# Deferred-work scheduling of the projection filler jobs, and the epsilon term of the attention sub-norm

A Trainium2 kernel in Tile, reviewed for correctness before it was run.

## The reference

~~~python
import math
import jax, jax.numpy as jnp
from jax import lax
import numpy as np
D_MODEL = 1024
BATCH = 1
SEQ = 1024
DEPTH = 1
ATTN_WIDTH = D_MODEL // 2
ATTN_HEAD_DIM = 64
ATTN_QK_DIM = ATTN_HEAD_DIM // 2
ATTN_HEADS = ATTN_WIDTH // ATTN_HEAD_DIM
POOL_WIDTH = D_MODEL // 4
POOL_WINDOWS = (2, 4, 8, 16)
POOL_GROUPS = len(POOL_WINDOWS)
POOL_GROUP_DIM = POOL_WIDTH // POOL_GROUPS
CONV_WIDTH = D_MODEL // 4
CONV_GROUPS = 4
CONV_K = 3
MIX_WIDTH = ATTN_WIDTH + POOL_WIDTH + CONV_WIDTH
IN_WIDTH = 3 * ATTN_WIDTH + POOL_WIDTH + 3 * CONV_WIDTH
D_FF = ((8 * D_MODEL // 3 + 255) // 256) * 256
Q_BLOCK = 128
EPS = 1e-6
kernel_name = "hymba_style_diffattn_pool_shortconv_encoder"
def rmsnorm(x, g):
    xf = x.astype(jnp.float32)
    y = xf * lax.rsqrt(jnp.mean(xf * xf, axis=-1, keepdims=True) + EPS)
    return (y * g.astype(jnp.float32)).astype(x.dtype)
def alibi_slopes(n_heads):
    return jnp.asarray(np.array([2.0 ** (-8.0 * (h + 1) / n_heads) for h in range(n_heads)], dtype=np.float32))
def diff_attention(q, k, v, lam, slopes):
    b_, s_ = q.shape[0], q.shape[1]
    nblk = s_ // Q_BLOCK
    scale = ATTN_QK_DIM ** -0.5
    qb = q.reshape(b_, nblk, Q_BLOCK, ATTN_HEADS, 2, ATTN_QK_DIM).transpose(1, 0, 2, 3, 4, 5)
    kpos = jnp.arange(s_)
    def one_block(args):
        qi, blk = args
        qpos = blk * Q_BLOCK + jnp.arange(Q_BLOCK)
        dist = jnp.abs(qpos[:, None] - kpos[None, :]).astype(jnp.float32)
        bias = -slopes[:, None, None] * dist[None]
        s = jnp.einsum('bqhpd,bkhpd->bphqk', qi, k).astype(jnp.float32) * scale + bias
        p = jax.nn.softmax(s, axis=-1)
        w = p[:, 0] - lam * p[:, 1]
        return jnp.einsum('bhqk,bkhd->bqhd', w.astype(v.dtype), v)
    out = lax.map(one_block, (qb, jnp.arange(nblk)))
    return out.transpose(1, 0, 2, 3, 4).reshape(b_, s_, ATTN_HEADS, ATTN_HEAD_DIM)
def multiscale_pool(u, w_pool, pool_scale):
    b_, s_, _ = u.shape
    uf = u.astype(jnp.float32)
    csum = jnp.concatenate([jnp.zeros((b_, 1, POOL_WIDTH), jnp.float32), jnp.cumsum(uf, axis=1)], axis=1)
    t = jnp.arange(s_)
    pooled = []
    for g, w in enumerate(POOL_WINDOWS):
        cg = csum[..., g * POOL_GROUP_DIM:(g + 1) * POOL_GROUP_DIM]
        lo = jnp.clip(t - w // 2, 0, s_)
        hi = jnp.clip(t + w - w // 2, 0, s_)
        total = jnp.take(cg, hi, axis=1) - jnp.take(cg, lo, axis=1)
        cnt = (hi - lo).astype(jnp.float32)
        pooled.append(total / cnt[None, :, None])
    pooled = jnp.stack(pooled, axis=2)
    diff = pooled - uf.reshape(b_, s_, POOL_GROUPS, POOL_GROUP_DIM)
    mixed = jnp.einsum('bsgc,gcd->bsgd', diff, w_pool.astype(jnp.float32))
    return (mixed.reshape(b_, s_, POOL_WIDTH) * pool_scale.astype(jnp.float32)).astype(u.dtype)
def short_gated_conv(b_gate, c_gate, xh, conv_w):
    u = c_gate * xh
    up = jnp.pad(u, ((0, 0), (1, 1), (0, 0)))
    y = conv_w[0] * up[:, :-2] + conv_w[1] * up[:, 1:-1] + conv_w[2] * up[:, 2:]
    return b_gate * y
def modulate(h, shift, scale):
    return h * (1.0 + scale[:, None, :]) + shift[:, None, :]
def setup_inputs(seed: int = 0) -> dict:
    key = jax.random.key(seed)
    ks = jax.random.split(key, 20)
    f32 = jnp.float32
    n = lambda k, shape, s: jax.random.normal(k, shape, f32) * s
    return {
        "x": n(ks[0], (BATCH, SEQ, D_MODEL), 1.0),
        "c": n(ks[1], (BATCH, D_MODEL), 1.0),
        "w_ada": n(ks[2], (DEPTH, D_MODEL, 6 * D_MODEL), D_MODEL ** -0.5),
        "b_ada": n(ks[3], (DEPTH, 6 * D_MODEL), 0.02),
        "g_mix": 1.0 + n(ks[4], (DEPTH, D_MODEL), 0.1),
        "w_in": n(ks[5], (DEPTH, D_MODEL, IN_WIDTH), D_MODEL ** -0.5),
        "lambda_q1": n(ks[6], (DEPTH, ATTN_QK_DIM), 0.1),
        "lambda_k1": n(ks[7], (DEPTH, ATTN_QK_DIM), 0.1),
        "lambda_q2": n(ks[8], (DEPTH, ATTN_QK_DIM), 0.1),
        "lambda_k2": n(ks[9], (DEPTH, ATTN_QK_DIM), 0.1),
        "g_subln": 1.0 + n(ks[10], (DEPTH, ATTN_WIDTH), 0.1),
        "w_pool": n(ks[11], (DEPTH, POOL_GROUPS, POOL_GROUP_DIM, POOL_GROUP_DIM), POOL_GROUP_DIM ** -0.5),
        "pool_scale": 1.0 + n(ks[12], (DEPTH, POOL_WIDTH), 0.1),
        "conv_w": n(ks[13], (DEPTH, CONV_K, CONV_WIDTH), 0.5),
        "w_out": n(ks[14], (DEPTH, MIX_WIDTH, D_MODEL), MIX_WIDTH ** -0.5),
        "g_ffn": 1.0 + n(ks[15], (DEPTH, D_MODEL), 0.1),
        "w_gate_up": n(ks[16], (DEPTH, D_MODEL, 2 * D_FF), D_MODEL ** -0.5),
        "w_down": n(ks[17], (DEPTH, D_FF, D_MODEL), D_FF ** -0.5),
        "g_final": 1.0 + n(ks[18], (D_MODEL,), 0.1),
    }
def reference(x, c, w_ada, b_ada, g_mix, w_in, lambda_q1, lambda_k1, lambda_q2, lambda_k2,
              g_subln, w_pool, pool_scale, conv_w, w_out, g_ffn, w_gate_up, w_down, g_final):
    b_, s_, _ = x.shape
    slopes = alibi_slopes(ATTN_HEADS)
    c_act = jax.nn.silu(c)
    o_q, o_k, o_v = ATTN_WIDTH, 2 * ATTN_WIDTH, 3 * ATTN_WIDTH
    o_p = o_v + POOL_WIDTH
    o_b, o_c = o_p + CONV_WIDTH, o_p + 2 * CONV_WIDTH
    for l in range(DEPTH):
        mod = c_act @ w_ada[l] + b_ada[l]
        sh1, sc1, gt1, sh2, sc2, gt2 = jnp.split(mod, 6, axis=-1)
        h = modulate(rmsnorm(x, g_mix[l]), sh1, sc1)
        proj = h @ w_in[l]
        q = proj[..., :o_q].reshape(b_, s_, ATTN_HEADS, 2, ATTN_QK_DIM)
        k = proj[..., o_q:o_k].reshape(b_, s_, ATTN_HEADS, 2, ATTN_QK_DIM)
        v = proj[..., o_k:o_v].reshape(b_, s_, ATTN_HEADS, ATTN_HEAD_DIM)
        u_pool = proj[..., o_v:o_p]
        b_gate, c_gate, x_conv = proj[..., o_p:o_b], proj[..., o_b:o_c], proj[..., o_c:]
        lambda_init = 0.8 - 0.6 * math.exp(-0.3 * l)
        lam = (jnp.exp(jnp.sum(lambda_q1[l].astype(jnp.float32) * lambda_k1[l].astype(jnp.float32)))
               - jnp.exp(jnp.sum(lambda_q2[l].astype(jnp.float32) * lambda_k2[l].astype(jnp.float32)))
               + lambda_init)
        attn = diff_attention(q, k, v, lam, slopes)
        attn = rmsnorm(attn, g_subln[l].reshape(ATTN_HEADS, ATTN_HEAD_DIM)) * (1.0 - lambda_init)
        y_a = attn.reshape(b_, s_, ATTN_WIDTH)
        y_b = multiscale_pool(u_pool, w_pool[l], pool_scale[l])
        y_c = short_gated_conv(b_gate, c_gate, x_conv, conv_w[l])
        mixed = jnp.concatenate([y_a, y_b, y_c], axis=-1) @ w_out[l]
        x = x + gt1[:, None, :] * mixed
        h = modulate(rmsnorm(x, g_ffn[l]), sh2, sc2)
        gate, up = jnp.split(h @ w_gate_up[l], 2, axis=-1)
        x = x + gt2[:, None, :] * ((jax.nn.silu(gate) * up) @ w_down[l])
    return rmsnorm(x, g_final)
_drawn_inputs = setup_inputs
def setup_inputs(seed=0):
    import zlib
    import numpy as np
    out = dict(_drawn_inputs(seed))
    spreads = {}
    factors = {'lambda_q1': 8.0, 'lambda_k1': 8.0, 'lambda_q2': 6.15, 'lambda_k2': 8.0}
    for name, (base, spread) in spreads.items():
        noise = np.random.default_rng([zlib.crc32(name.encode()), seed]).standard_normal(out[name].shape)
        drawn = base * np.exp(spread * noise) if base else spread * noise
        out[name] = __import__('jax').numpy.asarray(drawn.astype(out[name].dtype))
    for name, factor in factors.items():
        out[name] = (out[name] * factor).astype(out[name].dtype)
    return out
~~~

## The kernel before

This version passed the check below.

Parts that the change does not touch are left out, as marked.

~~~python
from collections import deque
from contextlib import ExitStack
import concourse.bass as bass
import concourse.tile as tile
from concourse import mybir
from concourse._compat import with_exitstack
F32 = mybir.dt.float32
F32R = mybir.dt.float32r
I32 = mybir.dt.int32
BF16 = mybir.dt.bfloat16
AF = mybir.ActivationFunctionType
ALU = mybir.AluOpType
AX = mybir.AxisListType
PSUM = bass.MemoryType.PSUM
DRAM = bass.MemoryType.DRAM
P = 128
S = 1024
D = 1024
NK = D // P
NH = 8
DQ = 32
DV = 64
DFF = 2816
NF = DFF // P
EPS = 1e-6
LAMBDA_INIT = 0.8 - 0.6
QSCALE = DQ ** -0.5
WINDOWS = (2, 4, 8, 16)
NB = 24
PRIO_START, PRIO_SCORE, PRIO_TAIL, PRIO_LOAD, PRIO_DONE = 50, 70, 75, 0, 0
PRE_STEPS, FILL_END, OUT_AT = 14, 59, 63
MM_US, AV_US, GEMV_US = 0.232, 3.8, 1.3
# ... lines 33 to 39 left out
):
# ... lines 41 to 45 left out
    const = ctx.enter_context(tc.tile_pool(name="const", bufs=1))
    dram = ctx.enter_context(tc.tile_pool(name="dram", bufs=1, space=DRAM))
    wst = ctx.enter_context(tc.tile_pool(name="wst", bufs=2))
    small = ctx.enter_context(tc.tile_pool(name="small", bufs=4))
    qk_dram = {(a, j): dram.tile([2, P, S], F32R, name=f"{a}_dram{j}") for a in "qk" for j in range(4)}
    x1_dram = dram.tile([8, P, D], F32, name="x1_dram")
    gt_dram = dram.tile([2, D], F32, name="gt_dram")
    t_dram = dram.tile([3, P, 4, S // 2], F32, name="t_dram")
    a_dram = dram.tile([7, NF // 2, P, S // 2], F32, name="a_dram")
    y_dram = dram.tile([NK, P, S], F32, name="y_dram")
    est = ExitStack()
    early = est.enter_context(tc.tile_pool(name="early", bufs=1))
    ist = ExitStack()
    init = ist.enter_context(tc.tile_pool(name="init", bufs=1))
    NV = 84
    vcol = const.tile([P, NV], F32, name="vcol")
    nc.sync.dma_start(vcol, vecs)
    tab = const.tile([P, P + 34], F32, name="tab")
# ... lines 64 to 66 left out
    ones = const.tile([P, 1], F32, name="ones")
    nc.vector.memset(ones, 1.0)
    cz = early.tile([P, 8, 32], F32, name="cz")
    nc.vector.memset(cz, 0.0)
    cact = init.tile([P, 8], F32, name="cact")
    nc.scalar.activation(cact, vcol[:, 76:84], AF.Silu)
    nc.vector.tensor_copy(cz[:, :, 0], cact)
    modc = const.tile([P, 48], F32, name="modc")
    amul = const.tile([P, 2, NK], F32, name="amul")
    gs8 = early.tile([P, 4], F32, name="gs8")
    neglam = early.tile([P, 1], F32, name="neglam")
    psM = ctx.enter_context(tc.tile_pool(name="psM", bufs=2, space=PSUM))
    psS = est.enter_context(tc.tile_pool(name="psS", bufs=2, space=PSUM))
    psT = est.enter_context(tc.tile_pool(name="psT", bufs=2, space=PSUM))
    hst = ExitStack()
    hpool = hst.enter_context(tc.tile_pool(name="hpool", bufs=1, side="right"))
    hh = [hpool.tile([P, S], F32R, tag=f"hh{k}", name=f"hh{k}") for k in range(NK)]
    hl = [hpool.tile([P, S], F32R, tag=f"hl{k}", name=f"hl{k}") for k in range(NK)]
    def inv_sqrt(dst, v, eng):
        n = v.shape[1]
        i = small.tile([P, 8], I32, tag="ni", name="ni")[:, :n]
        t = small.tile([P, 8], F32, tag="nt", name="nt")[:, :n]
        nc.vector.tensor_scalar(i, v.bitcast(I32), 1, None, op0=ALU.arith_shift_right)
        nc.vector.tensor_scalar(dst.bitcast(I32), i, -1.0, float(0x5F3759DF), op0=ALU.mult, op1=ALU.add)
        for _ in range(3):
# ... lines 92 to 99 left out
    RS = float(2 ** 26)
    def inv_rms(dst, s, b):
        w = small.tile([P, 4], F32, tag="nw", name="nw")
# ... lines 103 to 105 left out
        ts(v, s, RS / D, b, op0=ALU.mult, op1=ALU.add)
        ts(i, v.bitcast(I32), 1, None, op0=ALU.arith_shift_right)
        ts(dst.bitcast(I32), i, -1.0, float(0x5F3759DF), op0=ALU.mult, op1=ALU.add)
        ts(nv, v, -1.0, None, op0=ALU.mult)
        for c in (3.0, 12.0, 768.0):
            ts(h, dst, dst, nv, op0=ALU.mult, op1=ALU.mult)
# ... lines 112 to 117 left out
    def mod_cols(rows, n, pool, tag):
        pc = pool.tile([P, 512], F32, tag=tag, name="pc")
# ... lines 120 to 124 left out
    def prep(src, hi_eng, lo_eng, pool=wst, bufs=2):
        raw = pool.tile([P, NK, P], F32, tag="raw", name="raw", bufs=bufs)
        nc.sync.dma_start(raw, src)
        hi = pool.tile([P, NK, P], F32R, tag="hi", name="whi", bufs=bufs)
        lo = pool.tile([P, NK, P], F32R, tag="lo", name="wlo", bufs=bufs)
# ... lines 130 to 136 left out
    pq = psS.tile([P, S], F32, tag="S", name="pq")
    pk = psS.tile([P, S], F32, tag="S", name="pk")
    with ExitStack() as st:
        sx = st.enter_context(tc.tile_pool(name="sx", bufs=1))
        sw = st.enter_context(tc.tile_pool(name="sw", bufs=2))
        xt, wad = [], {}
        def load_x(u):
            for t in range(4 * u, 4 * u + 4, 2):
                a = sw.tile([P, 2, D], F32, tag="wada", name="x2", bufs=9)
                for i in range(2):
                    nc.sync.dma_start(a[:, i], x[(t + i) * P:(t + i + 1) * P, :])
                    xt.append(a[:, i])
        def load_ada(q):
            for n in (q, 4 + q):
                wad[n] = sw.tile([P, 8, 256], F32, tag="wada", name="wada", bufs=9)
# ... lines 152 to 155 left out
        load_ada(0)
        w0.append(prep(w_in[4], nc.scalar, nc.vector))
        for q in range(1, 4):
            load_ada(q)
        lamv = init.tile([P, 4, DQ], F32, name="lamv")
        nc.sync.dma_start(lamv.rearrange("p a b -> p (a b)"), lams4.to_broadcast([P, 4 * DQ]))
        nc.vector.tensor_scalar(gs8, vcol[:, 64:68], 1.0 - LAMBDA_INIT, None, op0=ALU.mult)
        ss = sx.tile([P, 8], F32, name="ss")
        rs = sx.tile([P, 8], F32, name="rs")
        rs2 = sx.tile([P, 8], F32, name="rs2")
        xT = sx.tile([P, NK, S], F32, name="xT")
        rb = sx.tile([P, S], F32, name="rb")
        sq1 = sx.tile([P, P], F32, name="sq1")
        nc.gpsimd.memset(sq1, 1.0)
        dgs = {}
        def x_tile(t):
            nc.scalar.activation(rb, xt[t], AF.Square, accum_out=ss[:, t:t + 1])
            for g, (pool, tag) in enumerate(((psM, "mm"), (psT, "pt"))):
                pt = pool.tile([P, 512], F32, tag=tag, name="ptx")
# ... lines 175 to 177 left out
                src = pt.rearrange("p (k n) -> p k n", n=P)
                if g == 0 and t % 2 == 0:
                    nc.scalar.copy(dst, src)
                else:
                    nc.vector.tensor_copy(dst, src)
        def r_half(u):
            sl = slice(4 * u, 4 * u + 4)
            nc.vector.tensor_scalar(rs[:, sl], ss[:, sl], 1.0 / D, EPS, op0=ALU.mult, op1=ALU.add)
            inv_sqrt(rs2[:, sl], rs[:, sl], nc.vector)
            for t in range(4 * u, 4 * u + 4):
                dg = dgs[t] = sw.tile([P, P], F32, tag="dg", name="dg", bufs=4)
                nc.vector.tensor_scalar(dg, ident, rs2[:, t:t + 1], None, op0=ALU.mult)
        def r_rows(u):
            pr = psT.tile([P, 512], F32, tag="pt", name="pr")
# ... lines 192 to 198 left out
        def gemv(q):
            pgs[q] = pt = psT.tile([P, 512], F32, tag="pt", name="pg")
# ... lines 201 to 205 left out
        def mod_fin(q):
            rows = sw.tile([P, 512], F32, tag="rows", name="rows", bufs=1)
            nc.scalar.copy(rows, pgs[q])
            pc = psT.tile([P, 512], F32, tag="pt", name="pc")
# ... lines 210 to 216 left out
        def first_mm(q, u):
            hs = slice(u * 512, u * 512 + 512)
            for k in (2 * q, 2 * q + 1):
                xk = xT[:, k, hs]
                if u and k < 4:
                    scale_x(k, u, nc.vector)
                nc.vector.tensor_scalar(xk, xk, amul[:, 0, k:k + 1], modc[:, k:k + 1], op0=ALU.mult, op1=ALU.add)
                nc.scalar.copy(hh[k][:, hs], xk)
                nc.vector.tensor_tensor(hl[k][:, hs], xk, f(hh[k][:, hs]), op=ALU.subtract)
            for (hi, lo), ps in zip(w0, (pq[:, hs], pk[:, hs])):
                for k in (2 * q, 2 * q + 1):
                    for i, (wt, b) in enumerate(((hi, hh), (lo, hh), (hi, hl))):
                        nc.tensor.matmul(ps, wt[:, k, :], b[k][:, hs],
                                         start=(k == 0 and i == 0), stop=(k == NK - 1 and i == 2))
        for t in range(4):
            x_tile(t)
# ... lines 233 to 238 left out
        for k in range(NK):
            scale_x(k, 0, nc.gpsimd)
        r_half(1)
        def hi(fn, *a):
# ... lines 243 to 248 left out
        for k in range(4, 8):
            scale_x(k, 1, nc.gpsimd)
        gemv(1)
        first_mm(0, 1)
# ... lines 253 to 263 left out
        lamp = init.tile([P, 2, DQ], F32, name="lamp")
        nc.vector.tensor_tensor(lamp[:, 0, :], lamv[:, 0, :], lamv[:, 1, :], op=ALU.mult)
        nc.vector.tensor_tensor(lamp[:, 1, :], lamv[:, 2, :], lamv[:, 3, :], op=ALU.mult)
        lams = init.tile([P, 2], F32, name="lams")
        nc.vector.tensor_reduce(lams, lamp, axis=AX.X, op=ALU.add)
        lame = init.tile([P, 2], F32, name="lame")
        nc.scalar.activation(lame, lams, AF.Exp)
        nc.vector.tensor_tensor(neglam, lame[:, 1:2], lame[:, 0:1], op=ALU.subtract)
        nc.vector.tensor_scalar(neglam, neglam, -LAMBDA_INIT, None, op0=ALU.add)
    ist.close()
    ap = est.enter_context(tc.tile_pool(name="ap", bufs=1))
    diag = ap.tile([P, NH, P], BF16, name="diag")
    ident_bf = ap.tile([P, P], BF16, name="ident_bf")
    nc.gpsimd.dma_start(diag, k_diag)
    nc.vector.tensor_copy(ident_bf, ident)
    sst = ExitStack()
    sp_ = sst.enter_context(tc.tile_pool(name="sp", bufs=1, side="right"))
    def proj_steps(w, done):
        hi, lo = w
        pp = []
        for half in range(2):
            pp.append(psM.tile([P, 512], F32, tag="mm", name=f"pp{half}"))
            hs = slice(half * 512, half * 512 + 512)
            for k in range(NK):
                for i, (a, b) in enumerate(((hi, hh), (lo, hh), (hi, hl))):
                    nc.tensor.matmul(pp[half], a[:, k, :], b[k][:, hs],
                                     start=(k == 0 and i == 0), stop=(k == NK - 1 and i == 2))
                if k % 2 == 1:
                    yield 6 * MM_US
        return done(pp)
    stacks, spilled = {}, set()
    def spill(pair, which, parts, scale):
        th = sp_.tile([P, S], F32R, tag="pU", name="qkh", bufs=1)
        tl = sp_.tile([P, S], F32R, tag="pA", name="qkl", bufs=1)
# ... lines 298 to 305 left out
    def load_stack(h, which):
        tt = ap.tile([P, 2, S], F32R, tag="st" + which, name="st" + which, bufs=2)
        src = qk_dram[(which, h // 2)]
        r0 = 64 * (h % 2)
        nc.gpsimd.dma_start(tt[96:96 + NB], (k_qb[h] if which == "q" else k_kb)
                            .unsqueeze(1).to_broadcast([NB, 2, S]))
        for i, part in enumerate((0, 0, 1) if which == "q" else (0, 1, 0)):
            nc.gpsimd.dma_start(tt[i * 32:(i + 1) * 32],
                                src[part, r0:r0 + 64, :].rearrange("(p r) n -> r p n", p=2))
        stacks[(which, h)] = tt
    vnat = {}
    def vdone(pair):
        def fn(pp):
            vT = sp_.tile([P, S], F32, tag="pB", name="vT", bufs=1)
            for u in range(2):
                nc.scalar.copy(vT[:, u * 512:(u + 1) * 512], pp[u])
            def late():
                vn = ap.tile([P, NK, P], F32, tag="vn", name="vn", bufs=2)
                for u in range(2):
                    pt = psM.tile([P, 512], F32, tag="mm", name="ptv")
# ... lines 326 to 329 left out
                vnat[pair] = vn
            return late
        return fn
    def ystore(idx, ap_, lo=0, n=S):
        nc.sync.dma_start(y_dram[idx, :, lo:lo + n], ap_)
    def pooldone(ci):
        def fn(pp):
            W = 1040
            U = sp_.tile([P, W], F32, tag="pU", name="pU", bufs=1)
            A = sp_.tile([P, W], F32, tag="pA", name="pA", bufs=1)
            B = sp_.tile([P, W], F32, tag="pB", name="pB", bufs=1)
            nc.gpsimd.memset(U[:, 0:8], 0.0)
            nc.gpsimd.memset(U[:, 1032:1040], 0.0)
            for u in range(2):
                nc.scalar.copy(U[:, 8 + u * 512:8 + (u + 1) * 512], pp[u])
            g = nc.gpsimd
            g.tensor_tensor(A[:, 1:1039], U[:, 0:1038], U[:, 1:1039], op=ALU.add)
            if ci == 0:
# ... lines 348 to 353 left out
                for e0, c0 in ((8, 1), (1024, 9)):
                    g.tensor_tensor(T[pr, e0:e0 + 8], T[pr, e0:e0 + 8], cnt[pr, ci, c0:c0 + 8], op=ALU.mult)
                    g.tensor_tensor(U[pr, e0:e0 + 8], T[pr, e0:e0 + 8], U[pr, e0:e0 + 8], op=ALU.subtract)
                nc.vector.scalar_tensor_tensor(U[pr, 16:1024], T[pr, 16:1024], cnt[pr, ci, 0:1], U[pr, 16:1024],
                                       op0=ALU.mult, op1=ALU.subtract)
            wp = sp_.tile([P, P], F32, tag="wp", name="wp", bufs=1)
            nc.gpsimd.memset(wp, 0.0)
            nc.sync.dma_start(wp[0:64, 0:64], w_pool[2 * ci])
            nc.sync.dma_start(wp[64:P, 64:P], w_pool[2 * ci + 1])
            def late():
                for u in range(2):
                    pt = psM.tile([P, 512], F32, tag="mm", name="ptp")
                    nc.tensor.matmul(pt, wp, U[:, 8 + u * 512:8 + (u + 1) * 512], start=True, stop=True)
                    ys = ap.tile([P, 512], F32, tag="ysf", name="ys", bufs=1)
                    nc.scalar.activation(ys, pt, AF.Copy, scale=vcol[:, 68 + ci:69 + ci])
                    ystore(4 + ci, ys, u * 512, 512)
            late.at = 5
            return late
        return fn
    cv = {}
    def conv_c(ci):
        def fn(pp):
            cs = sp_.tile([P, S], F32, tag="pA", name="cs", bufs=1)
            for u in range(2):
                nc.scalar.copy(cs[:, u * 512:(u + 1) * 512], pp[u])
            cv["c"] = cs
        return fn
    def conv_x(ci):
        def fn(pp):
            U = sp_.tile([P, 1026], F32, tag="pU", name="cU", bufs=1)
            nc.gpsimd.memset(U[:, 0:1], 0.0)
            nc.gpsimd.memset(U[:, 1025:1026], 0.0)
            for u in range(2):
                nc.vector.tensor_tensor(U[:, 1 + u * 512:1 + (u + 1) * 512], pp[u],
                                        cv["c"][:, u * 512:(u + 1) * 512], op=ALU.mult)
            t = sp_.tile([P, S], F32, tag="pB", name="ct", bufs=1)
# ... lines 390 to 395 left out
    def conv_b(ci):
        def fn(pp):
            for u in range(2):
                ys = ap.tile([P, 512], F32, tag="ysf", name="ysc", bufs=1)
# ... lines 400 to 403 left out
    def ada_steps(n, u, wt):
        pt = psM.tile([P, 512], F32, tag="mm", name="pga")
# ... lines 406 to 410 left out
        if u == 0:
            ada_rows[n] = sp_.tile([P, 512], F32, tag="rows", name="rows2", bufs=1)
            nc.scalar.copy(ada_rows[n], pt)
            return None
        rows = ada_rows[n]
        nc.vector.tensor_tensor(rows, rows, pt, op=ALU.add)
        def late():
            if 6 <= n < 10:
                mod_cols(rows, n, psM, "mm")
            else:
                pb = psM.tile([P, 512], F32, tag="mm", name="pb")
                nc.tensor.matmul(pb[0:1, :], ones, rows, start=True, stop=True)
                r1 = ap.tile([P, 512], F32, tag="ysf", name="row1", bufs=1)
                nc.scalar.copy(r1[0:1, :], pb[0:1, :])
                nc.sync.dma_start(gt_dram[n // 6:n // 6 + 1, (n % 2) * 512:(n % 2) * 512 + 512], r1[0:1, :])
        return late
    def ada_load(n, u):
        wt = sp_.tile([P, 4, 512], F32, tag="wad", name="wada2", bufs=1)
# ... lines 429 to 431 left out
    def qk(u, p):
        h, qb = u // 8, u % 8
        if qb % 4 == 0 and p == 0:
            ctxs[u // 4] = {"zt": small.tile([P, 2, 4], F32, tag="zt", name="zt"), "dt": []}
        zt = ctxs[u // 4]["zt"]
        slot = qb % 4
        Q, K = stacks[("q", h)], stacks[("k", h)]
        qs = slice(qb * P, (qb + 1) * P)
        sp = psS.tile([P, S], F32, tag="S", name="sp")
# ... lines 441 to 445 left out
        nm = small.tile([P, 1], F32, tag="nm", name="nm")
        nc.vector.tensor_reduce(nm, sp, axis=AX.X, op=ALU.max, negate=True)
        e = ap.tile([P, S], F32, tag="E", name="E", bufs=5)
        nc.scalar.activation(e, sp, AF.Exp, bias=nm, accum_out=zt[:, p, slot:slot + 1])
        ctxs[u // 4].setdefault(slot, []).append(e)
    def combine_e(u):
        cx = ctxs[u // 4]
        slot = u % 4
        zt, E = cx["zt"], cx[slot]
        r = small.tile([P, 1], F32, tag="r", name="r")
        nc.vector.reciprocal(r, zt[:, 1, slot:slot + 1])
        nr = small.tile([P, 1], F32, tag="nr", name="nr")
        nc.vector.scalar_tensor_tensor(nr, zt[:, 0, slot:slot + 1], neglam, r, op0=ALU.mult, op1=ALU.mult)
        nc.vector.scalar_tensor_tensor(E[0], E[1], nr, E[0], op0=ALU.mult, op1=ALU.add)
    def transpose_e(u, g):
        cx = ctxs[u // 4]
        slot = u % 4
        E = cx[slot]
        if slot % 2 == 0 and g == 0:
            cx["dt"].append(ap.tile([P, NK, 256], F32, tag="dt", name="dt", bufs=2))
        dt = cx["dt"][-1]
        pt = psT.tile([P, 512], F32, tag="pt", name="ptd")
# ... lines 468 to 472 left out
    def tail_av(w):
# ... lines 474 to 477 left out
        po = psT.tile([P, 512], F32, tag="pt", name="po")
# ... lines 479 to 483 left out
        oT = ap.tile([P, 256], F32, tag="oT", name="oT", bufs=2)
        nc.scalar.copy(oT, po[:, :256])
        cx["oT"] = oT
    def tail_norm(w):
        h = w // 2
        cx = ctxs[w]
        zt, oT = cx["zt"], cx["oT"]
        pn = psT.tile([P, 512], F32, tag="pt", name="pn")
        for j in range(2):
            nc.tensor.transpose(pn[:, j * P:(j + 1) * P], oT[:, j * P:(j + 1) * P], ident)
        o4 = ap.tile([P, 4, DV], F32, tag="o4", name="o4", bufs=2)
        nc.scalar.copy(o4.rearrange("p (s j) d -> p s j d", s=2),
                       pn[:, :256].rearrange("p (j s d) -> p s j d", j=2, s=2))
        sq = ap.tile([P, 4, DV], F32, tag="sq", name="sq", bufs=1)
        nc.vector.tensor_tensor(sq, o4, o4, op=ALU.mult)
        ms = small.tile([P, 4], F32, tag="ms", name="ms")
        nc.vector.tensor_reduce(ms, sq, axis=AX.X, op=ALU.add)
        z2 = small.tile([P, 4], F32, tag="z2", name="z2")
        nc.gpsimd.tensor_tensor(z2, zt[:, 0, :], zt[:, 0, :], op=ALU.mult)
        nc.gpsimd.tensor_scalar(z2, z2, EPS, None, op0=ALU.mult)
        vv = small.tile([P, 4], F32, tag="vv", name="vv")
        nc.vector.scalar_tensor_tensor(vv, ms, 1.0 / DV, z2, op0=ALU.mult, op1=ALU.add)
        rr = small.tile([P, 4], F32, tag="rr", name="rr")
        inv_sqrt(rr, vv, nc.vector)
        key = (h // 2, w % 2)
        if key not in yn:
            yn[key] = ap.tile([P, 4, P], F32, tag="yn", name="yn", bufs=2)
        c0 = (h % 2) * DV
        nc.vector.tensor_tensor(yn[key][:, :, c0:c0 + DV], o4,
                                rr.unsqueeze(2).to_broadcast([P, 4, DV]), op=ALU.mult)
    def tail_y(w):
        h = w // 2
        if h % 2 == 0:
            return
        pair, win = h // 2, w % 2
        yt = yn[(pair, win)]
        py = psT.tile([P, 512], F32, tag="pt", name="py")
        for b in range(4):
            nc.tensor.transpose(py[:, b * P:(b + 1) * P], yt[:, b, :], ident)
        ys = ap.tile([P, 512], F32, tag="ysa", name="ysa", bufs=1)
# ... lines 524 to 535 left out
    def gate_bc(r, gt):
        n = 2 + 3 * r
        m = wst.tile([P, D], F32, tag="lo", name="m_bc")
# ... lines 539 to 543 left out
    for j in range(1, 4):
        jobs.append(job(j, lambda pp, j=j: spill(j, "q", pp, QSCALE)))
        jobs.append(job(4 + j, lambda pp, j=j: spill(j, "k", pp, 1.0)))
        jobs.append(job(8 + j, vdone(j)))
        if j < 3:
            jobs.append(job(11 + j, pooldone(j - 1)))
    for ci in range(2):
        jobs.append(job(16 + ci, conv_c(ci)))
        jobs.append(job(18 + ci, conv_x(ci)))
        jobs.append(job(14 + ci, conv_b(ci)))
    n_proj = len(jobs)
    halves = [ada_job(n, u) for n in range(4, 12) for u in range(2)]
    first = n_proj - len(halves)
    jobs = deque(y for i, x in enumerate(jobs) for y in ([x] if i < first else [x, halves[i - first]]))
    woh, wol = [], []
    def wo_load(k):
        raw = wst.tile([P, D], F32, tag=("raw", "hi", "lo")[k % 3], name="wor")
        nc.sync.dma_start(raw, w_out[k * P:(k + 1) * P, :])
        woh.append(hpool.tile([P, D], F32R, tag=f"hh{k}", name=f"woh{k}"))
        wol.append(hpool.tile([P, D], F32R, tag=f"hl{k}", name=f"wol{k}"))
        nc.scalar.copy(woh[k], raw)
        nc.vector.tensor_tensor(wol[k], raw, f(woh[k]), op=ALU.subtract)
    fill_us = n_proj * 48 * MM_US + len(halves) * GEMV_US + 15 * AV_US
    state = {"cur": None, "next": None, "late": None}
    prog = [0.0]
    def feed():
        if state["next"] is None and jobs:
            load, gen = jobs.popleft()
            state["next"] = gen(load())
    def step():
        if state["cur"] is None:
            feed()
            state["cur"], state["next"] = state["next"], None
            state["n"] = 0
            if state["cur"] is None:
                if state["late"]:
                    state["late"]()
                    state["late"] = None
                    return True
                return False
            feed()
        try:
            prog[0] += next(state["cur"])
            state["n"] += 1
            if state["late"] and state["n"] == getattr(state["late"], "at", 3):
                state["late"]()
                state["late"] = None
        except StopIteration as e:
            state["cur"] = None
            if state["late"]:
                state["late"]()
            state["late"] = e.value
        return True
    x1t = {}
    def out_steps(t, pool, bufs, xpool=None):
        ts_ = slice(t * P, (t + 1) * P)
        yr = pool.tile([P, NK, P], F32, tag="yr", name="yr", bufs=1)
        nc.sync.dma_start(yr, y_dram[:, :, ts_].rearrange("k p n -> p k n"))
        ys = []
        for a in (0, 4):
            yh = pool.tile([P, 4, P], F32R, tag=f"yh{a}", name="yh", bufs=bufs)
            yl = pool.tile([P, 4, P], F32R, tag=f"yl{a}", name="yl", bufs=bufs)
            nc.scalar.copy(yh, yr[:, a:a + 4])
            nc.vector.tensor_tensor(yl, yr[:, a:a + 4], f(yh), op=ALU.subtract)
            ys.append((yh, yl))
        xt = xpool.tile([P, D], F32, name="xe") if xpool else opA.tile([P, D], F32, tag="xt", name="xt", bufs=2)
        nc.sync.dma_start(xt, x[ts_, :])
        for u in range(2):
            us = slice(u * 512, (u + 1) * 512)
            po = psM.tile([P, 512], F32, tag="mm", name="po")
            for k in range(NK):
                yh, yl = ys[k // 4]
                for i, (a, b) in enumerate(((yh, woh), (yl, woh), (yh, wol))):
                    nc.tensor.matmul(po, a[:, k % 4, :], b[k][:, us], start=(k == 0 and i == 0),
                                     stop=(k == NK - 1 and i == 2))
            nc.vector.tensor_tensor(po, po, gt1[:, us], op=ALU.mult)
            nc.vector.tensor_tensor(xt[:, us], xt[:, us], po, op=ALU.add)
# ... lines 621 to 631 left out
    NU = NH * 8
# ... lines 633 to 635 left out
    def pump(c):
        goal = base + (fill_us - base) * c / FILL_END
        while prog[0] < goal and step():
            pass
    order_pe = ExitStack()
    order_pe.enter_context(tc.manual_schedule(engines={mybir.EngineType.PE}))
    outs = []
    for u in range(NU + 4):
        b = u - 1
        live = u < NU
        if live:
            h = u // 8
            if u % 8 == 0 and h + 1 < NH:
                while ("k", (h + 1) // 2) not in spilled:
                    step()
                load_stack(h + 1, "q")
                load_stack(h + 1, "k")
            with tc.high_priority(PRIO_SCORE):
                qk(u, 0)
        with tc.high_priority(PRIO_SCORE):
            if 0 <= b < NU:
                combine_e(b)
        pump(u + 0.25)
        with tc.high_priority(PRIO_TAIL):
            if b % 4 == 0 and b >= 4 and b // 4 <= 2 * NH:
                tail_av(b // 4 - 1)
                prog[0] += AV_US
        if live:
            pump(u + 0.5)
            with tc.high_priority(PRIO_SCORE):
                qk(u, 1)
            pump(u + 0.75)
        if not jobs and state["cur"] is None and live and not woh:
            if state["late"]:
                step()
            for k in range(NK):
                wo_load(k)
        if outs:
            next(outs[0], None)
        with tc.high_priority(PRIO_SCORE):
            if 0 <= b < NU:
                transpose_e(b, 0)
        with tc.high_priority(PRIO_TAIL):
            if b % 4 == 1 and b >= 5:
                tail_norm(b // 4 - 1)
            if b % 4 == 2 and b >= 6:
                tail_y(b // 4 - 1)
        pump(u + 1)
        with tc.high_priority(PRIO_SCORE):
            if 0 <= b < NU:
                transpose_e(b, 1)
        if u == OUT_AT:
            while step():
                pass
            sst.close()
            opA = hst.enter_context(tc.tile_pool(name="opA", bufs=1, side="right"))
            gt1 = gate_bc(0, opA.tile([P, D], F32, tag="gt1", name="gt1"))
            outs = [out_steps(0, opA, 1), out_steps(1, opA, 1)]
        elif outs and u % 2 == 1:
            for _ in outs.pop(0):
                pass
    order_pe.close()
    est.close()
    H = S // 2
    fst = ExitStack()
    fp = fst.enter_context(tc.tile_pool(name="fp", bufs=1))
    psB = ctx.enter_context(tc.tile_pool(name="psB", bufs=1, space=PSUM))
    bm = {n: [fp.tile([P, 4, H], F32R, name=f"{n}{x}") for x in "hl"] for n in ("b11", "b21", "b22", "t1")}
# ... lines 704 to 706 left out
    def bank():
        return psB.tile([P, H], F32, tag="g", name="g", bufs=6)
    wt, bk = {}, {}
    def w_raw(fi, up):
        raw = (gq if up else wst).tile([P, NK, P], F32, tag="raw", name="raw", bufs=1 if up else 2)
        nc.sync.dma_start(raw, w_gate_up[NF * up + fi])
        return raw
    def w_pair(pool, th, tl, raw, n=NK, bufs=2):
        hi = pool.tile([P, n, P], F32R, tag=th, name=th, bufs=bufs)
        lo = pool.tile([P, n, P], F32R, tag=tl, name=tl, bufs=bufs)
# ... lines 717 to 723 left out
    def w_s12(fi):
        w = wt[fi]
        g, u = w["g"], w["u"]
        a = gr.tile([P, NK, P], F32, tag="sr", name="s12", bufs=2)
        nc.gpsimd.tensor_tensor(a[:, 0:4], u[:, 0:4], u[:, 4:8], op=ALU.add)
        nc.vector.tensor_tensor(a[:, 4:8], a[:, 0:4], g[:, 0:4], op=ALU.subtract)
        w["s2"] = a[:, 4:8]
        w["s12"] = w_pair(gr, "h2", "l2", a)
    def w_s34(fi):
        w = wt[fi]
        g, u = w["g"], w["u"]
        b = gr.tile([P, NK, P], F32, tag="sr", name="s34", bufs=2)
        nc.gpsimd.tensor_tensor(b[:, 0:4], g[:, 0:4], u[:, 0:4], op=ALU.subtract)
        nc.vector.tensor_tensor(b[:, 4:8], g[:, 4:8], w["s2"], op=ALU.subtract)
        w["s34"] = w_pair(gq, "h3", "l3", b, bufs=1)
# ... lines 739 to 741 left out
    def prod(ps, w, k0, b, first, last, cs=slice(0, H)):
        hi, lo = w
        bh, bl = bm[b]
        for k in range(4):
            for i, (x, y) in enumerate(((hi, bh), (lo, bh), (hi, bl))):
                nc.tensor.matmul(ps[:, cs], x[:, k0 + k, :], y[:, k, cs],
                                 start=(first and k == 0 and i == 0), stop=(last and k == 3 and i == 2))
    def full(w, k0, b):
        ps = bank()
        prod(ps, w, k0, b, True, True)
        return ps
    with ExitStack() as st:
        op = st.enter_context(tc.tile_pool(name="op", bufs=1))
# ... lines 755 to 758 left out
        def norm2(t):
            xt = x1t[t]
            s2 = small.tile([P, 2], F32, tag="s2", name="s2")
# ... lines 762 to 767 left out
            else:
                xh = op.tile([P, D], F32, tag="xh", name="xh", bufs=1)
                nc.scalar.activation(xh, xt, AF.Square, accum_out=s2[:, 0:1])
            r2 = small.tile([P, 1], F32, tag="r2", name="r2")
            inv_rms(r2, s2[:, 0:1], RS * EPS)
            nc.vector.tensor_scalar(xh, xt, r2, None, op0=ALU.mult)
            xhat[t] = xh
        def transpose2(t):
            xh = xhat[t]
            ht = op.tile([P, NK, P], F32, tag="ht", name="ht", bufs=3)
            for u in range(2):
                pt = psM.tile([P, H], F32, tag="mm", name="pth") if t == 7 else bank()
# ... lines 780 to 782 left out
                for b in range(4):
                    k = 4 * u + b
                    if u and t in (3, 7):
                        nc.vector.tensor_scalar(ht[:, k, :], pt[:, b * P:(b + 1) * P], amul[:, 1, k:k + 1],
                                                modc[:, 24 + k:25 + k], op0=ALU.mult, op1=ALU.add)
# ... lines 788 to 797 left out
        def combine(j):
# ... lines 799 to 801 left out
            t1, t2, t3, t4 = (op.tile([P, 4, P], F32, tag=f"t{i}", name=f"t{i}", bufs=1) for i in range(1, 5))
            ge = nc.vector if j == 3 else nc.gpsimd
            ge.tensor_tensor(t1, b12, b11, op=ALU.subtract)
            for n, raw in (("t1", t1), ("b22", b22)):
                split(bm[n][0][:, :, cs], bm[n][1][:, :, cs], raw)
            nc.vector.tensor_tensor(t2, b22, t1, op=ALU.subtract)
            nc.gpsimd.tensor_tensor(t3, b22, b12, op=ALU.subtract)
            nc.gpsimd.tensor_tensor(t4, b21, t2, op=ALU.subtract)
            for i, raw in enumerate((t2, t3, t4)):
                if j < 3:
# ... lines 812 to 828 left out
        gr = ctx.enter_context(tc.tile_pool(name="gr", bufs=1, side="right"))
        gst = ExitStack()
        gq = gst.enter_context(tc.tile_pool(name="gq", bufs=1, side="right"))
        gt2 = gr.tile([P, D], F32, name="gt2")
        w_up(0)
        part = slice(0, 3 * P)
        for n in ("t2", "t3", "t4"):
            bm[n] = [gq.tile([P, 4, H], F32R, name=f"{n}{x}") for x in "hl"]
# ... lines 837 to 855 left out
    gp = fst.enter_context(tc.tile_pool(name="gp", bufs=1))
    ev = {}
    def tmp(n):
        return gp.tile([P, H], F32, tag=n, name=n)
    def add(d, a, b, op=ALU.add):
        nc.vector.tensor_tensor(d, a, b, op=op)
    def add_p(d, a, b, op=ALU.add):
        nc.gpsimd.tensor_tensor(d, a, b, op=op)
    def s1(fi, ps=None):
        w = wt[fi]
        e = ev[fi] = {n: tmp(n) for n in ("t0", "c11", "x", "p5")}
# ... lines 867 to 870 left out
    def s2(fi):
        w, e = wt[fi], ev[fi]
        act = gp.tile([P, S], F32, tag="act", name="act", bufs=2)
# ... lines 874 to 892 left out
        ss = gp.tile([P, 3, H], F32, tag="ss", name="ss")
# ... lines 894 to 896 left out
        add_p(a21, a11, a21, ALU.subtract)
        nc.gpsimd.dma_start(a_dram[3:6, m].rearrange("s p n -> p s n"), ss)
        nc.gpsimd.dma_start(a_dram[6, m], a21)
    w_a22(0)
    for fi in range(NF):
# ... lines 902 to 916 left out
    NM = NF // 2
    wd = w_down.rearrange("(m two p) n -> two p m n", two=2, p=P)
    B, late = {}, deque()
    def a_in(i, m, n):
        if i:
            raw = B["rq"].tile([P, 2, H], F32, tag="araw", name="araw", bufs=3)[:, :n]
        else:
            raw = gr.tile([P, 2, H], F32, tag="sr", name="araw", bufs=2)[:, :n]
        B["in"] = nc.sync.dma_start(raw, a_dram[i, m:m + n].rearrange("m p n -> p m n"))
        return raw
    def pair(pool, th, tl, raw, n):
        if n < 2:
            hi, lo = (B["rq"].tile([P, 1, H], F32R, tag="1" + t, name="s" + t) for t in (th, tl))
        else:
            hi, lo = (pool.tile([P, 2, H], F32R, tag=t, name="s" + t, bufs=2) for t in (th, tl))
# ... lines 932 to 937 left out
    def down_mm(acc, t, i, a, b, first, last):
        (ah, al), (dh, dl) = a, b
        ts_ = slice(t * P, (t + 1) * P)
        for c, (x, y) in enumerate(((ah, dh), (al, dh), (ah, dl))):
            nc.tensor.matmul(acc, x[:, i, ts_], y[:, i], start=first and c == 0, stop=last and c == 2)
    ms = [(m, min(2, NM - m)) for m in range(0, NM, 2)]
    def down(ai, get, acc, done=None, nt=0):
        held = []
        for m, n in ms:
# ... lines 947 to 949 left out
            left = (NM - m + 1) // 2
            for _ in range(-(-len(late) // left)):
                late.popleft()()
            if m + 2 * nt >= NM:
                held.append((m, n, ops))
                continue
            for i in range(n):
# ... lines 957 to 964 left out
    def banks(lo):
        if lo:
            return [psM.tile([P, H], F32, tag="mm", name="acc") for _ in range(2)] + [bank(), bank()]
        return [bank() for _ in range(4)]
    def open_blocks():
        fst.close()
        rp = ctx.enter_context(tc.tile_pool(name="rp", bufs=1))
        rq = B["rq"] = ctx.enter_context(tc.tile_pool(name="rq", bufs=1, side="right"))
        for n in ("11", "21"):
            B[n] = rp.tile([P, NM, H], F32, name="b" + n)
        rp = ctx.enter_context(tc.tile_pool(name="rp2", bufs=1))
        B["22"] = rp.tile([P, NM, H], F32, name="b22")
        B["12"] = rq.tile([P, NM, H], F32, name="b12")
        B["ca"] = rp.tile([P, 4, D], F32, name="ca")
        B["u"] = rq.tile([P, 4, H], F32, name="u")
        B["g"] = rp.tile([P, D], F32, name="gfin")
        B["sq"] = rq.tile([P, H], F32, name="sq")
        B["ssq"] = rq.tile([P, 8, 2], F32, name="ssq")
# ... lines 983 to 997 left out
    def pre_21(m, n):
        b_load(blk("21", m, n), 1, 0, m, n, nc.gpsimd)
    def pre_22(m, n):
        b_load(blk("22", m, n), 1, 1, m, n, nc.gpsimd)
    def pre_12(m, n):
        b_load(blk("12", m, n), 0, 1, m, n, nc.gpsimd)
        if m < 2:
            b_load(blk("11", m, n), 0, 0, m, n, nc.gpsimd)
        (add_p if m % 4 == 2 else add)(blk("12", m, n), blk("12", m, n), blk("11", m, n), ALU.subtract)
    def chain(get, *pres):
# ... lines 1008 to 1013 left out
    def get_11(m, n):
        if m == 2:
            open_blocks()
        if m < 2:
            raw = wst.tile([P, 2, H], F32, tag="raw", name="rawd")[:, :n]
# ... lines 1019 to 1033 left out
    def after(fn, acc):
        for t in range(4):
            late.append(lambda t=t: fn(t, acc[t]))
    def ev1(t, acc):
        nc.scalar.copy(us[:, t], acc)
# ... lines 1039 to 1042 left out
    def ev6(t, acc):
        xr = B["rq"].tile([P, D], F32, tag="xr", name="xr", bufs=2)
# ... lines 1045 to 1049 left out
    def square(c, t, u):
        nc.scalar.activation(B["sq"], c[:, u * H:(u + 1) * H], AF.Square, accum_out=ssq[:, t, u:u + 1])
        if u:
            nc.vector.tensor_scalar(ssq[:, t, 1:2], ssq[:, t, 1:2], RS / D, RS * EPS, op0=ALU.mult, op1=ALU.add)
    def finish(c, t):
        r2 = small.tile([P, 2], F32, tag="r3", name="r3")
# ... lines 1056 to 1096 left out
_OUTS = [((1, 1024, 1024), 'float32')]
# ... lines 1098 to 1120 left out
def _constants():
# ... lines 1122 to 1124 left out
    slopes = np.array([2.0 ** (-8.0 * (h + 1) / NH) for h in range(NH)], dtype=np.float64)
    d = np.abs(np.arange(P)[:, None] - np.arange(P)[None, :])
    diag = (-slopes[None, :, None] * d[:, None, :]).astype(np.float32)
    kb = np.zeros((NB, S), np.float32)
    qb = np.zeros((NH, NB, S), np.float32)
# ... lines 1130 to 1152 left out
def kernel(**inputs):
# ... lines 1154 to 1160 left out
    for name, a in _arrays(inputs).items():
        arrays[f"in_{name}_dram"] = a
        args.append(nc.dram_tensor(f"in_{name}_dram", a.shape, _mybir.dt.from_np(a.dtype), kind="ExternalInput").ap())
    for i, (shape, dtype) in enumerate(_OUTS):
        dt = _mybir.dt.from_np(_np.dtype(dtype))
        args.append(nc.dram_tensor(f"out_{i}_dram", shape, dt, kind="ExternalOutput").ap())
# ... lines 1167 to 1171 left out
~~~

## The change

The deferred half of a filler job, such as the V transposes or the pool matmul, used to be flushed when the next job ended, even when that job was only a short modulation GEMV. The change keeps a queue of deferred closures, each with its own countdown of filler steps that runs across jobs. The pool closure waits eight steps, so that its GpSimd chain can finish before the tensor engine needs the result. The `EPS * z^2` term of the attention norm becomes one Vector instruction in place of two GpSimd instructions.

~~~diff
--- before.py
+++ after.py
@@ -366,9 +366,9 @@
                     nc.tensor.matmul(pt, wp, U[:, 8 + u * 512:8 + (u + 1) * 512], start=True, stop=True)
                     ys = ap.tile([P, 512], F32, tag="ysf", name="ys", bufs=1)
                     nc.scalar.activation(ys, pt, AF.Copy, scale=vcol[:, 68 + ci:69 + ci])
                     ystore(4 + ci, ys, u * 512, 512)
-            late.at = 5
+            late.at = 8
             return late
         return fn
     cv = {}
     def conv_c(ci):
@@ -498,10 +498,9 @@
         nc.vector.tensor_tensor(sq, o4, o4, op=ALU.mult)
         ms = small.tile([P, 4], F32, tag="ms", name="ms")
         nc.vector.tensor_reduce(ms, sq, axis=AX.X, op=ALU.add)
         z2 = small.tile([P, 4], F32, tag="z2", name="z2")
-        nc.gpsimd.tensor_tensor(z2, zt[:, 0, :], zt[:, 0, :], op=ALU.mult)
-        nc.gpsimd.tensor_scalar(z2, z2, EPS, None, op0=ALU.mult)
+        nc.vector.scalar_tensor_tensor(z2, zt[:, 0, :], EPS, zt[:, 0, :], op0=ALU.mult, op1=ALU.mult)
         vv = small.tile([P, 4], F32, tag="vv", name="vv")
         nc.vector.scalar_tensor_tensor(vv, ms, 1.0 / DV, z2, op0=ALU.mult, op1=ALU.add)
         rr = small.tile([P, 4], F32, tag="rr", name="rr")
         inv_sqrt(rr, vv, nc.vector)
@@ -563,9 +562,9 @@
         wol.append(hpool.tile([P, D], F32R, tag=f"hl{k}", name=f"wol{k}"))
         nc.scalar.copy(woh[k], raw)
         nc.vector.tensor_tensor(wol[k], raw, f(woh[k]), op=ALU.subtract)
     fill_us = n_proj * 48 * MM_US + len(halves) * GEMV_US + 15 * AV_US
-    state = {"cur": None, "next": None, "late": None}
+    state = {"cur": None, "next": None, "late": deque()}
     prog = [0.0]
     def feed():
         if state["next"] is None and jobs:
             load, gen = jobs.popleft()
@@ -573,27 +572,25 @@
     def step():
         if state["cur"] is None:
             feed()
             state["cur"], state["next"] = state["next"], None
-            state["n"] = 0
             if state["cur"] is None:
                 if state["late"]:
-                    state["late"]()
-                    state["late"] = None
+                    state["late"].popleft()[1]()
                     return True
                 return False
             feed()
         try:
             prog[0] += next(state["cur"])
-            state["n"] += 1
-            if state["late"] and state["n"] == getattr(state["late"], "at", 3):
-                state["late"]()
-                state["late"] = None
+            for x in list(state["late"]):
+                x[0] -= 1
+                if x[0] == 0:
+                    state["late"].remove(x)
+                    x[1]()
         except StopIteration as e:
             state["cur"] = None
-            if state["late"]:
-                state["late"]()
-            state["late"] = e.value
+            if e.value:
+                state["late"].append([getattr(e.value, "at", 3), e.value])
         return True
     x1t = {}
     def out_steps(t, pool, bufs, xpool=None):
         ts_ = slice(t * P, (t + 1) * P)
@@ -665,9 +662,9 @@
             with tc.high_priority(PRIO_SCORE):
                 qk(u, 1)
             pump(u + 0.75)
         if not jobs and state["cur"] is None and live and not woh:
-            if state["late"]:
+            while state["late"]:
                 step()
             for k in range(NK):
                 wo_load(k)
         if outs:
~~~

## The check

The check is the build for the chip, then a run in the instruction-level simulator with its race detector on. The run must end, and the outputs must be finite and agree with the reference within bounds. The ways it can end:

A. it passes
B. a data race: two accesses to the same memory (SBUF, PSUM or DRAM) that nothing orders, a PSUM bank conflict among them
C. a semaphore race: a wait that different increments can meet, or an increment or clear that is not ordered with a wait and can change what the wait sees
D. deadlock or hang: instructions wait on each other for ever, whether the build finds the cycle, the simulator stops, or the run times out
E. NaN or inf turns up in an output or on the way
F. wrong values: finite, but they differ from the reference by more than the check allows
G. a read of memory that was never written or still holds another tile's data, or an access out of bounds
H. the build refuses the kernel: no space, an operand or instruction that the hardware rules do not allow, or a check of the builder such as low-precision accumulation
I. the chip stops the program with an error

## The review, before the run

**Sub-norm.** `scalar_tensor_tensor(z2, zt[:, 0, :], EPS, zt[:, 0, :], mult, mult)` computes (z·EPS)·z on [P, 4] fp32. That equals the old product up to rounding. Both reads sit in the same SBUF partitions, and Tile orders them after the Exp accumulators. Safe.

**Queue mechanics.** `for x in list(state["late"])` iterates over a copy, so removing an entry is safe. Each entry fires once, because it is removed at zero or popped when idle. `while state["late"]: step()` ends: with no current or next job each step pops one entry, and otherwise a job advances. Safe.

**Job order.** The 16 halves follow the last 16 projection jobs, so each pool job is followed by an ada half and then by the next q job. Example: pool0, ada(5,0), q2, ada(5,1).

**V closure (3 steps).** After v1 come ada(4,1) and then pool0. With one yield per ada half it fires at pool0's step 2. Only `pp0` is live in `psM` then, so one of the two slots rotates for `ptv`. `vT` (tag `pB`) is read before pool0's `B` is traced. Safe.

**Ada closure (3 steps).** It fires at step 3 of the following projection, in half 0. It reads `rows` before the next u == 0 half takes that tag's single slot. Safe.

**Pool closure (8 steps).** This place deserves the least trust.
- Before the change it fired at ada(5,0)'s StopIteration, before q2 had allocated anything in `psM`.
- `ada_steps` has its yields in omitted lines. `fill_us` budgets `len(halves) * GEMV_US`, which points to one yield per half.
- The countdown is then 8→7 in ada(5,0), with no decrement on StopIteration. q2's yields bring it 6, 5, 4, 3 (half 0) and 2, 1, 0 (half 1), so it fires at q2's seventh yield.

By then q2 has written `pp[0]` in full and `pp[1]` through k = 5. `psM` is `bufs=2`, and both tiles carry tag `mm`, so both slots are occupied. The closure now needs a third: `pt = psM.tile([P, 512], F32, tag="mm", name="ptp")`, first written by `nc.tensor.matmul(pt, wp, U[...])`.

What could free a slot:
- `pp[0]` and `pp[1]` are released only after q2's `spill` has read them.
- `spill` evacuates them into `th = sp_.tile([P, S], F32R, tag="pU", name="qkh", bufs=1)`.
- The only `pU` slot belongs to the pool's `U` until its last reader has finished.
- The last readers of `U` are the closure's two matmuls, and those are waiting for the `psM` slot.

The cycle is: `ptp` waits for `pp[0]`'s slot, which waits for the `th` write, which waits for `U`'s release, which waits for the `ptp` matmul. Reordering on ScalarE cannot break it, because the copy of `pp[0]` has no destination. PE is also under `tc.manual_schedule`, so `pp[1]`'s k = 6 and 7 matmuls stay behind the blocked one. pool1, ada(7,0), q3 repeats the pattern. A slot cycle of this kind is reported when Tile schedules the kernel, before any simulation.

Two or three yields per ada half would still land in half 1 (q2's sixth or fifth yield). With four, the closure would fire at q2's fourth yield with only `pp[0]` live, and it would build. That is the main way this forecast could be wrong.

**Other outcomes.** Tile derives semaphores and same-slot ordering from the accesses, so moving the closure does not create a race. Had it fired in time, it would read the correct `U` and `wp` before their tags are reused, so wrong or stale values are unlikely. No new operand form is illegal, and no SBUF is added.

Chances: A 0.17, B 0.01, C 0.01, D 0.77, E 0.005, F 0.01, G 0.01, H 0.01, I 0.005.

Forecast: D

## The result

The version deadlocked.

~~~text
DeadlockException: Deadlock detected!
Tile wp_2502 (needed by I-2503, InstMemset from kernel.py::360) is waiting for a slot of tag 'wp' (without tag= or offset=, a tile's tag is its name) of pool 'sp' (bufs=1); all of that tag's slots are held by wp_1513.
Tile stq_1878 (needed by I-1879, InstDMACopy from kernel.py::310) is waiting for a slot of tag 'stq' (without tag= or offset=, a tile's tag is its name) of pool 'ap' (bufs=2); all of that tag's slots are held by stq_1299, stq_790.
Tile stk_1883 (needed by I-1884, InstDMACopy from kernel.py::310) is waiting for a slot of tag 'stk' (without tag= or offset=, a tile's tag is its name) of pool 'ap' (bufs=2); all of that tag's slots are held by stk_1304, stk_795.
Tile wada2_1798 (needed by I-1799, InstDMACopy from kernel.py::429) is waiting for a slot of tag 'wad' of pool 'sp' (bufs=1); all of that tag's slots are held by wada2_1551.
Tile whi_2023 (needed by I-2025, InstTensorCopy from kernel.py::132) is waiting for a slot of tag 'hi' of pool 'wst' (bufs=2); all of that tag's slots are held by whi_1519, whi_1752.
Tile qkh_1742 (needed by I-1744, InstActivation from kernel.py::300) is waiting for a slot of tag 'pU' of pool 'sp' (bufs=1); all of that tag's slots are held by pU_1494.
Tile ptp_1665 (needed by I-1666, InstMatmult from kernel.py::366) is waiting for a slot of tag 'mm' of pool 'psM' (bufs=2); all of that tag's slots are held by pp0_1553, pp1_1613.
Tile raw_2506 (needed by I-2507, InstDMACopy from kernel.py::127) is waiting for a slot of tag 'raw' (without tag= or offset=, a tile's tag is its name) of pool 'wst' (bufs=2); all of that tag's slots are held by raw_2021, raw_2228.
If the tiles on a line above must be live at the same time, raise bufs= for their tag or give some of them another tag.
  line 1164, in kernel: with _tile.TileContext(nc) as tc:
~~~

## Why

The fault is the new firing point of the pool closure. It comes from `late.at = 8` together with the countdown queue in `step()`. The queue no longer has the old flush in the `StopIteration` branch, `if state["late"]:` / `state["late"]()`.

**Job order.** The 16 halves follow the last 16 of the appended projection jobs. Counted back from the end, pool0 is followed by ada(5,0) and then q2. `pooldone` is created only for ci 0 and 1. So `wp_1513` (holder) and `wp_2502` (waiter) belong to pool0 and pool1, and the stall follows pool0.

**Firing point.** The closure is queued at pool0's `StopIteration` with a count of 8. Each yield of ada(5,0) and of q2 takes one off. A half of a projection yields four times, so `pp1` is allocated on q2's fifth resumption. The tool shows `pp0_1553` and `pp1_1613` holding both `mm` slots when `ptp_1665` asks for one. The closure therefore fired at q2's fifth to eighth yield, and ada(5,0) yielded at most three times. Its yields are in omitted lines, so the exact number is not settled.

**Cycle, in code order.** The order is `pU_1494` (pool0's `U`), `pp0_1553`, `pp1_1613`, `ptp_1665`, and last `qkh_1742`, the destination in q2's `spill`.
- `ptp` waits for the earlier `pp0` and `pp1`. Tag `mm` has two slots, and `ptp` is written after both.
- Those two are freed only after q2's `spill`, which is later in code, has read them.
- The spill's `qkh` waits for the single `pU` slot, held by the earlier `pU_1494`.
- `U` is freed only after the closure's matmuls, `nc.tensor.matmul(pt, wp, U[...`, and those wait for `ptp`.

This ring closes through slots alone. `tc.manual_schedule` on PE is not needed for it, but it holds later PE work behind the blocked matmul. That fits the other lines: `stq_1878`, `stk_1883`, `wada2_1798` and `whi_2023` wait for tiles with PE readers that come later. `raw_2506` appears to follow from `whi_2023`: the `raw` tiles feed the copies in `prep`, and the copy at line 132 is the one that waits for `whi_2023`. `wp_2502` waits for `wp_1513`, which the blocked matmuls themselves read.

**Why the old version passed.** The old counter restarted with each job, and the closure ran at the latest when the next job ended. With at most three yields, ada(5,0) could not reach `at` = 5. The closure then ran at that half's end, before q2 allocated `pp0`.

Neither edit should be enough alone (not run). With the old flush, 8 would also have ended at ada(5,0)'s `StopIteration`. With the queue and 5, the closure would fire no later than q2's fourth yield if the half yields at least once.

**Smallest repair (not run).** Set `late.at = 4`. For any half with zero to three yields, the closure then fires no later than q2's fourth yield. Only `pp0` is live there, `ptp` takes the second slot, and `U` is read before the spill is traced. The same count holds for pool1, ada(7,0), q3. This removes the cycle, at the price of a shorter wait for the GpSimd chain.

A third `psM` slot does not fit. `psM` takes 2 banks, `psS` takes 2 × 2 and `psT` takes 2, which is all eight. A separate tag for `qkh` would also break the ring, but its SBUF room is not shown.

The `z2` rewrite and `while state["late"]:` have no part in the fault.

## On a chip

The build stops with the exception, so no program reaches a chip. This is more than a checker's objection: the slot waits form a real cycle, and a program that carried them out would hang. The Trainium skill's page "Debugging Trainium Hangs" lists unsatisfiable dependencies or semaphore waits as a cause of hangs; no chip run is shown.

## The review in hindsight

The review forecast the right letter and named the cycle that the tool's `ptp_1665` and `qkh_1742` lines point to. The deciding step was to count the closure's eight steps across job boundaries into q2, and then to ask "What could free a slot". That question led from `psM` through `spill`'s `th` to `pU` and back to the closure's own matmuls.

The seventh yield rested on one yield per ada half, inferred from `fill_us`. The review said so and checked other counts. Its exception, four yields, is now excluded: with four, `pp1` would not yet have been allocated, but the tool shows `pp1_1613` as a holder.

No real flaw shows. The `tc.manual_schedule` argument was not needed to close the ring; it fits most of the secondary waiters.

## What to carry to other kernels

When a change moves deferred work later, recount which tiles are live at the new firing point, per tag and against `bufs`, across job boundaries. Then follow each held slot to its release: if no slot of the tag is free and every release needs a slot that stays held until the deferred work itself has read it, the program deadlocks. A flush at a job boundary may be what keeps the slots free, so removing it needs the same count as raising a delay.
